# A change to a kernel

A Trainium2 kernel in Tile. Each change is traced through the code before it is run; then its result is given, and at the end why.

## The reference

~~~python
import numpy as np
def setup_inputs():
    batch, seq, dim = 32, 1024, 2048
    return {
        "grad_output": np.random.randn(batch, seq, dim).astype(np.float32),
    }
def reference(grad_output: np.ndarray) -> np.ndarray:
    return np.sum(grad_output, axis=(0, 1)).astype(np.float32)
import numpy as _np_drawn
_drawn = setup_inputs
def setup_inputs():
    _np_drawn.random.seed(23049383)
    return _drawn()
~~~

## The kernel

This version passes the check below.

~~~python
from contextlib import ExitStack
import concourse.bass as bass
import concourse.tile as tile
from concourse import bass_utils, mybir
from concourse._compat import with_exitstack
P = 128
SLOTS = 3
TILE = 8
TILES = 30
WIDE = 4
DIRECT = 13
LAST = (1, 1)
LOOPS = 9
LANES = 4
FILLER = 256
LEFT = ((0, 512, 1), (512, 512, 2), (1024, 512, 3))
RIGHT = ((1536, 256, 0), (1792, 256, 1))
@with_exitstack
def kernel_body(
    ctx: ExitStack,
    tc: tile.TileContext,
    grad_output: bass.AP,
    out: bass.AP,
):
    nc = tc.nc
    fp32 = mybir.dt.float32
    D = out.shape[-1]
    flat = grad_output.rearrange("b s d -> (b s) d")
    R = flat.shape[0]
    assert (1 + TILE * TILES + DIRECT + sum(LAST)) * P == R
    assert TILES == SLOTS * (LOOPS + 1) and (DIRECT - 1) % LANES == 0
    const_pool = ctx.enter_context(tc.tile_pool(name="const", bufs=1))
    psum_pool = ctx.enter_context(tc.tile_pool(name="psum", bufs=1, space=bass.MemoryType.PSUM))
    ring = const_pool.tile([P, SLOTS * TILE * D], fp32)
    head = const_pool.tile([P, D], fp32)
    ones = const_pool.tile([P, 1], fp32)
    warm = const_pool.tile([1, 1], fp32)
    res = head[0:1, :]
    psum = psum_pool.tile([P, 6 * 512], fp32)
    one, vec, end, used, mm, cp, done = (
        tc.alloc_semaphore(n) for n in ("one", "vec", "end", "used", "mm", "cp", "done")
    )
    head_in = tc.alloc_semaphore("head")
    slot_in = [tc.alloc_semaphore(f"slot{s}") for s in range(SLOTS)]
    row_in = [tc.alloc_semaphore(f"row{j}") for j in range(LANES + 1)]
    last_in = [tc.alloc_semaphore(f"last{i}") for i in range(2 * len(LAST))]
    def rows(at, m):
        return ring[:, at * D : (at + m) * D]
    at_row = 0
    loads = []
    def load(m, dst, lane, after=None, first=None, lo=0, hi=D):
        nonlocal at_row
        if first is None:
            first = at_row
            at_row += P * m
        src = flat[first : first + P * m].rearrange("(p m) d -> p m d", p=P)[:, :, lo:hi]
        loads.append((dst.rearrange("p (m d) -> p m d", m=m), src, lane, after))
    load(1, head[:], head_in)
    for k in range(TILES):
        s = k % SLOTS
        load(TILE, rows(s * TILE, TILE), slot_in[s], (vec, k - 2) if k >= SLOTS else None)
    load(1, rows(LANES, 1), row_in[LANES], (vec, TILES - 2))
    for i in range(DIRECT - 1):
        j = i % LANES
        load(1, rows(j, 1), row_in[j], (used, i - LANES + 1) if i >= LANES else (vec, TILES - 2))
    cut = RIGHT[0][0]
    final = []
    at = (SLOTS * TILE - WIDE) * D
    for lo, hi, pieces in ((0, cut, LEFT), (cut, D, RIGHT)):
        first = at_row
        for m in LAST:
            lane = last_in[len(final)]
            n = m * (hi - lo)
            load(m, ring[:, at : at + n], lane, (end, 1), first, lo, hi)
            final.append((at, m, lo, hi, pieces, lane))
            first += P * m
            at += n
    def issue(dst, src, lane, after):
        dma = nc.sync.dma_start(out=dst, in_=src)
        if after is not None:
            dma._wait_ge(*after)
        dma.then_inc(lane, 16)
    section = tc.tile_critical(no_gpsimd_drain=True)
    section.__enter__()
    for x in loads:
        issue(*x)
    nc.gpsimd.memset(ones[:], 1.0).then_inc(one, 1)
    def take(engine, lane):
        engine.wait_ge(lane, 16).then_inc(lane, -16)
    def vadd(at, other, n):
        return nc.vector.tensor_add(out=rows(at, n), in0=rows(at, n), in1=other)
    def settle():
        nc.vector.drain(fusable=False)
    def fold(at, n):
        return vadd(at, rows(at + n, n), n)
    def tile_sum(s):
        at, before = s * TILE, (s - 1) % SLOTS * TILE
        take(nc.vector, slot_in[s])
        settle()
        vadd(at, rows(before, WIDE), WIDE).then_inc(vec, 1)
        settle()
        return fold(at, WIDE)
    take(nc.vector, slot_in[0])
    fold(0, WIDE)
    nc.vector.wait_ge(head_in, 16)
    settle()
    vadd(0, head[:], 1)
    with nc.vector.Fori(0, LOOPS):
        for s in (1, 2, 0):
            tile_sum(s)
    tile_sum(1)
    tile_sum(2).then_inc(end, 1)
    at = (SLOTS - 1) * TILE
    settle()
    fold(at, 2)
    settle()
    fold(at, 1).then_inc(end, 1)
    sums = {}
    for b, (lo, n, g) in enumerate(LEFT + RIGHT):
        sums[lo] = psum[32 * g : 32 * g + 1, 512 * b : 512 * b + n]
    ready = {}
    def add(at, pieces, base=0, wait=None, used=None, start=False, stop=False):
        for lo, n, g in pieces:
            x = at + lo - base
            mat = nc.tensor.matmul(sums[lo], lhsT=ones[:], rhs=ring[:, x : x + n], start=start, stop=stop)
            if wait is not None:
                mat._wait_ge(*wait)
                wait = None
            if stop:
                mat.then_inc(mm, 1)
                ready[lo] = len(ready) + 1
        if used is not None:
            mat.then_inc(used, 1)
    nc.tensor.wait_ge(one, 1)
    add(LANES * D, LEFT + RIGHT, wait=(row_in[LANES], 16), start=True)
    with nc.tensor.Fori(0, (DIRECT - 1) // LANES):
        for j in range(LANES):
            take(nc.tensor, row_in[j])
            if FILLER:
                nc.tensor.matmul(
                    psum[0:1, 5 * 512 : 5 * 512 + FILLER], lhsT=ones[:], rhs=ring[:, j * D : j * D + FILLER], start=True, stop=True
                )
            add(j * D, LEFT + RIGHT, used=used)
    add((SLOTS - 1) * TILE * D, LEFT + RIGHT, wait=(end, 2))
    for f, (at, m, lo, hi, pieces, lane) in enumerate(final):
        for j in range(m):
            stop = f % len(LAST) == len(LAST) - 1 and j == m - 1
            add(at + j * (hi - lo), pieces, lo, wait=None if j else (lane, 16), stop=stop)
    nc.scalar.copy(out=warm[:], in_=ones[0:1, :])._wait_ge(one, 1)
    for k, (lo, n, g) in enumerate(LEFT + RIGHT):
        copy = nc.vector.tensor_copy if k % 2 else nc.scalar.copy
        copy(out=res[:, lo : lo + n], in_=sums[lo])._wait_ge(mm, ready[lo]).then_inc(cp, 1)
    nc.sync.dma_start(out=out[None, :], in_=res)._wait_ge(cp, len(ready)).then_inc(done, 16)
    section.__exit__(None, None, None)
    with tc.tile_critical(no_gpsimd_drain=True):
        nc.sync.wait_ge(done, 16)
_INS = ['grad_output']
_OUTS = [((2048,), 'float32')]
def kernel(**inputs):
    import numpy as _np
    import concourse.bacc as _bacc
    import concourse.tile as _tile
    from concourse import mybir as _mybir
    from concourse.bass_utils import run_bass_kernel_spmd as _run
    nc = _bacc.Bacc("TRN2", target_bir_lowering=False, num_devices=1)
    arrays, args = {}, []
    for name in _INS:
        a = _np.ascontiguousarray(inputs[name])
        if a.dtype.kind in "iu":
            a = a.astype(_np.int64)
        arrays[f"in_{name}_dram"] = a
        args.append(nc.dram_tensor(f"in_{name}_dram", a.shape, _mybir.dt.from_np(a.dtype), kind="ExternalInput").ap())
    for i, (shape, dtype) in enumerate(_OUTS):
        dt = _mybir.dt.from_np(_np.dtype(dtype))
        args.append(nc.dram_tensor(f"out_{i}_dram", shape, dt, kind="ExternalOutput").ap())
    with _tile.TileContext(nc) as tc:
        kernel_body(tc, *args)
    r = _run(nc, [arrays], core_ids=[0])
    got = tuple(r.results[0][f"out_{i}_dram"] for i in range(len(_OUTS)))
    return got[0]
~~~

## The check

Each version is built for the chip and then run in the instruction-level simulator with its race detector on. The run must end, and the outputs must be finite and agree with the reference within bounds. A version can fail by a data race, a semaphore race, a deadlock, NaN or inf, wrong values, a read of memory that it has not written, or a refusal by the build. The simulator fills memory that was never written with NaN and refuses most reads of bytes that still belong to an earlier tile. Tile gives a tile its slot at its first write; tiles of one tag take their slots in the order in which the code first writes them, while other ready work may be reordered; a deadlock over slots is found when the kernel is built.

## Change 1, to the kernel above

~~~diff
--- before.py
+++ after.py
@@ -6,10 +6,11 @@
 P = 128
 SLOTS = 3
 TILE = 8
+FIRST = 4
 TILES = 30
 WIDE = 4
-DIRECT = 13
-LAST = (1, 1)
+SINGLES = 9
+LAST = 2
 LOOPS = 9
 LANES = 4
 FILLER = 256
@@ -27,23 +28,21 @@
     D = out.shape[-1]
     flat = grad_output.rearrange("b s d -> (b s) d")
     R = flat.shape[0]
-    assert (1 + TILE * TILES + DIRECT + sum(LAST)) * P == R
-    assert TILES == SLOTS * (LOOPS + 1) and (DIRECT - 1) % LANES == 0
+    assert (1 + FIRST + TILE * TILES + SINGLES + LAST) * P == R
+    assert TILES == SLOTS * (LOOPS + 1) and SINGLES % LANES == 1
     const_pool = ctx.enter_context(tc.tile_pool(name="const", bufs=1))
     psum_pool = ctx.enter_context(tc.tile_pool(name="psum", bufs=1, space=bass.MemoryType.PSUM))
     ring = const_pool.tile([P, SLOTS * TILE * D], fp32)
     head = const_pool.tile([P, D], fp32)
     ones = const_pool.tile([P, 1], fp32)
     warm = const_pool.tile([1, 1], fp32)
-    res = head[0:1, :]
-    psum = psum_pool.tile([P, 6 * 512], fp32)
-    one, vec, end, used, mm, cp, done = (
-        tc.alloc_semaphore(n) for n in ("one", "vec", "end", "used", "mm", "cp", "done")
-    )
-    head_in = tc.alloc_semaphore("head")
+    seen = const_pool.tile([1, 1], fp32)
+    psum = psum_pool.tile([P, 3 * 512], fp32)
+    names = ("one", "zero", "vec", "step", "used", "mm", "cp", "done")
+    one, zero, vec, step, used, mm, cp, done = (tc.alloc_semaphore(n) for n in names)
     slot_in = [tc.alloc_semaphore(f"slot{s}") for s in range(SLOTS)]
     row_in = [tc.alloc_semaphore(f"row{j}") for j in range(LANES + 1)]
-    last_in = [tc.alloc_semaphore(f"last{i}") for i in range(2 * len(LAST))]
+    last_in = [tc.alloc_semaphore(f"last{i}") for i in range(2 * LAST)]
     def rows(at, m):
         return ring[:, at * D : (at + m) * D]
     at_row = 0
@@ -55,71 +54,81 @@
             at_row += P * m
         src = flat[first : first + P * m].rearrange("(p m) d -> p m d", p=P)[:, :, lo:hi]
         loads.append((dst.rearrange("p (m d) -> p m d", m=m), src, lane, after))
-    load(1, head[:], head_in)
+    head_load = nc.sync.dma_start(out=head[:], in_=flat[:P]).ins
+    at_row = P
+    load(FIRST, rows(0, FIRST), slot_in[0])
     for k in range(TILES):
-        s = k % SLOTS
-        load(TILE, rows(s * TILE, TILE), slot_in[s], (vec, k - 2) if k >= SLOTS else None)
-    load(1, rows(LANES, 1), row_in[LANES], (vec, TILES - 2))
-    for i in range(DIRECT - 1):
-        j = i % LANES
-        load(1, rows(j, 1), row_in[j], (used, i - LANES + 1) if i >= LANES else (vec, TILES - 2))
+        s = (k + 1) % SLOTS
+        load(TILE, rows(s * TILE, TILE), slot_in[s], (vec, k - 1) if k > 1 else None)
+    free = (vec, TILES - 1)
+    at = TILE
+    single_at = [at + LANES] + [at + j for j in range(LANES)]
+    for i in range(SINGLES):
+        j = 0 if i == 0 else 1 + (i - 1) % LANES
+        load(1, rows(single_at[j], 1), row_in[j], (used, i - LANES) if i > LANES else free)
+    at = (TILE + LANES + 1) * D
+    final = []
     cut = RIGHT[0][0]
-    final = []
-    at = (SLOTS * TILE - WIDE) * D
     for lo, hi, pieces in ((0, cut, LEFT), (cut, D, RIGHT)):
-        first = at_row
-        for m in LAST:
+        for j in range(LAST):
+            n = hi - lo
             lane = last_in[len(final)]
-            n = m * (hi - lo)
-            load(m, ring[:, at : at + n], lane, (end, 1), first, lo, hi)
-            final.append((at, m, lo, hi, pieces, lane))
-            first += P * m
+            load(1, ring[:, at : at + n], lane, free, at_row + j * P, lo, hi)
+            final.append((at, lo, pieces, lane, j == LAST - 1))
             at += n
-    def issue(dst, src, lane, after):
+    nc.vector.tensor_copy(out=seen[:], in_=head[0:1, 0:1])
+    section = tc.tile_critical(no_gpsimd_drain=True)
+    inner = section.__enter__()
+    tc.declare_no_dep(inner, head_load, reason="the vector engine, which alone reads the row, has waited for it")
+    for dst, src, lane, after in loads:
         dma = nc.sync.dma_start(out=dst, in_=src)
         if after is not None:
             dma._wait_ge(*after)
         dma.then_inc(lane, 16)
-    section = tc.tile_critical(no_gpsimd_drain=True)
-    section.__enter__()
-    for x in loads:
-        issue(*x)
     nc.gpsimd.memset(ones[:], 1.0).then_inc(one, 1)
     def take(engine, lane):
         engine.wait_ge(lane, 16).then_inc(lane, -16)
+    def settle():
+        nc.vector.drain(fusable=False)
     def vadd(at, other, n):
         return nc.vector.tensor_add(out=rows(at, n), in0=rows(at, n), in1=other)
-    def settle():
-        nc.vector.drain(fusable=False)
-    def fold(at, n):
-        return vadd(at, rows(at + n, n), n)
-    def tile_sum(s):
-        at, before = s * TILE, (s - 1) % SLOTS * TILE
-        take(nc.vector, slot_in[s])
-        settle()
-        vadd(at, rows(before, WIDE), WIDE).then_inc(vec, 1)
-        settle()
-        return fold(at, WIDE)
+    nc.vector.memset(psum[:, : 2 * 512], 0.0).then_inc(zero, 1)
     take(nc.vector, slot_in[0])
-    fold(0, WIDE)
-    nc.vector.wait_ge(head_in, 16)
-    settle()
     vadd(0, head[:], 1)
     with nc.vector.Fori(0, LOOPS):
         for s in (1, 2, 0):
-            tile_sum(s)
-    tile_sum(1)
-    tile_sum(2).then_inc(end, 1)
-    at = (SLOTS - 1) * TILE
+            at, before = s * TILE, (s - 1) % SLOTS * TILE
+            take(nc.vector, slot_in[s])
+            settle()
+            vadd(at, rows(before, WIDE), WIDE).then_inc(vec, 1)
+            settle()
+            vadd(at, rows(at + WIDE, WIDE), WIDE)
     settle()
-    fold(at, 2)
-    settle()
-    fold(at, 1).then_inc(end, 1)
+    n_vec, n_step = TILES - SLOTS, 0
+    height = WIDE
+    for s, to in ((1, 3), (2, 2), (0, 1)):
+        at, before = s * TILE, (s - 1) % SLOTS * TILE
+        take(nc.vector, slot_in[s])
+        add = vadd(at, rows(before, height), height).then_inc(vec, 1)
+        if n_step:
+            add._wait_ge(step, n_step)
+        n_vec += 1
+        after = (vec, n_vec)
+        height = TILE
+        while height > to:
+            n = min(height // 2, height - to)
+            height -= n
+            vadd(at, rows(at + height, n), n)._wait_ge(*after).then_inc(step, 1)
+            n_step += 1
+            after = (step, n_step)
+    summed = after
     sums = {}
-    for b, (lo, n, g) in enumerate(LEFT + RIGHT):
-        sums[lo] = psum[32 * g : 32 * g + 1, 512 * b : 512 * b + n]
-    ready = {}
-    def add(at, pieces, base=0, wait=None, used=None, start=False, stop=False):
+    for bank, pieces in enumerate((LEFT, RIGHT)):
+        for lo, n, g in pieces:
+            sums[lo] = psum[32 * g : 32 * g + 1, 512 * bank : 512 * bank + n]
+    n_mm = 0
+    def add(at, pieces, base=0, wait=None, start=False, stop=False):
+        nonlocal n_mm
         for lo, n, g in pieces:
             x = at + lo - base
             mat = nc.tensor.matmul(sums[lo], lhsT=ones[:], rhs=ring[:, x : x + n], start=start, stop=stop)
@@ -128,32 +137,39 @@
                 wait = None
             if stop:
                 mat.then_inc(mm, 1)
-                ready[lo] = len(ready) + 1
-        if used is not None:
-            mat.then_inc(used, 1)
+                n_mm += 1
+        return mat
     nc.tensor.wait_ge(one, 1)
-    add(LANES * D, LEFT + RIGHT, wait=(row_in[LANES], 16), start=True)
-    with nc.tensor.Fori(0, (DIRECT - 1) // LANES):
-        for j in range(LANES):
-            take(nc.tensor, row_in[j])
+    nc.tensor.wait_ge(zero, 1)
+    add(single_at[0] * D, LEFT + RIGHT, wait=(row_in[0], 16), start=True)
+    with nc.tensor.Fori(0, (SINGLES - 1) // LANES):
+        for at, lane in zip(single_at[1:], row_in[1:]):
+            take(nc.tensor, lane)
             if FILLER:
                 nc.tensor.matmul(
-                    psum[0:1, 5 * 512 : 5 * 512 + FILLER], lhsT=ones[:], rhs=ring[:, j * D : j * D + FILLER], start=True, stop=True
+                    psum[0:1, 2 * 512 : 2 * 512 + FILLER], lhsT=ones[:], rhs=rows(at, 1)[:, :FILLER], start=True, stop=True
                 )
-            add(j * D, LEFT + RIGHT, used=used)
-    add((SLOTS - 1) * TILE * D, LEFT + RIGHT, wait=(end, 2))
-    for f, (at, m, lo, hi, pieces, lane) in enumerate(final):
-        for j in range(m):
-            stop = f % len(LAST) == len(LAST) - 1 and j == m - 1
-            add(at + j * (hi - lo), pieces, lo, wait=None if j else (lane, 16), stop=stop)
+            add(at * D, LEFT + RIGHT).then_inc(used, 1)
+    add(0, LEFT + RIGHT, wait=summed)
+    for at, lo, pieces, lane, stop in final:
+        add(at, pieces, lo, wait=(lane, 16), stop=stop)
     nc.scalar.copy(out=warm[:], in_=ones[0:1, :])._wait_ge(one, 1)
-    for k, (lo, n, g) in enumerate(LEFT + RIGHT):
-        copy = nc.vector.tensor_copy if k % 2 else nc.scalar.copy
-        copy(out=res[:, lo : lo + n], in_=sums[lo])._wait_ge(mm, ready[lo]).then_inc(cp, 1)
-    nc.sync.dma_start(out=out[None, :], in_=res)._wait_ge(cp, len(ready)).then_inc(done, 16)
+    parts = []
+    at = 2 * TILE * D
+    for bank, (pieces, copy) in enumerate(((LEFT, nc.scalar.copy), (RIGHT, nc.vector.tensor_copy))):
+        n = pieces[0][1]
+        lo, hi = 32 * pieces[0][2], 32 * pieces[-1][2] + 32
+        ready = len(LEFT) if bank == 0 else n_mm
+        res = ring[lo:hi, at : at + n]
+        copy(out=res, in_=psum[lo:hi, 512 * bank : 512 * bank + n])._wait_ge(mm, ready).then_inc(cp, 1)
+        parts.append((pieces[0][0], n, len(pieces), ring[lo:hi:32, at : at + n]))
+        at += n
+    for i, (lo, n, g, res) in enumerate(parts):
+        dst = out[lo : lo + g * n].rearrange("(g n) -> g n", g=g)
+        nc.sync.dma_start(out=dst, in_=res)._wait_ge(cp, i + 1).then_inc(done, 16)
     section.__exit__(None, None, None)
     with tc.tile_critical(no_gpsimd_drain=True):
-        nc.sync.wait_ge(done, 16)
+        nc.sync.wait_ge(done, 32)
 _INS = ['grad_output']
 _OUTS = [((2048,), 'float32')]
 def kernel(**inputs):
~~~

### Trace

1. Hunks in order.
   - Constants: `FIRST = 4`, `SINGLES = 9`, `LAST = 2` replace `DIRECT` and the `LAST` tuple.
   - Asserts are rewritten. `seen` is added, `psum` shrinks to three banks, and the semaphores `zero` and `step` come in while `end` and `head` go.
   - Loads: the head row moves to a tracked DMA before the critical section, a four-row load goes to slot 0, tile k goes to slot (k+1)%3, and singles and last pieces go to slot 1.
   - A tracked copy to `seen` and a `declare_no_dep` surround the section's start.
   - Vector: a memset of PSUM banks 0 and 1, the loop inlined, and a tail on `vec`/`step` waits without drains.
   - Tensor: LEFT in bank 0, RIGHT in bank 1, filler in bank 2.
   - Output: one ScalarE copy and one VectorE copy into slot 2, two output DMAs on `cp`, and a final wait of 32 on `done`.

2. Rows: 1 + 4 + 240 + 9 + 2 = 256, times 128 is 32768 = R. TILES = 30 = 3·10, and 9 % 4 = 1. Before the last pieces `at_row` is 254·128, so the last loads take rows 254·128 and 255·128, once for columns 0..1536 and once for 1536..2048. Each input row is covered once.

3. SBUF: `ring` is 3·8·2048·4 = 196608 bytes and `head` 8192, 204800 together, plus three four-byte tiles with padding. About 208 KiB is usable on trn2, and padding three small tiles does not fill the roughly 8,000 bytes left. Three PSUM banks fit.

4. Ring reuse. Tile 0 goes to slot 1, tile 1 to slot 2, tile 2 to slot 0 after `vec` 1. `vec` 1 is rows 8..11 += rows 0..3, the last read of slot 0's first contents. Tile 3 to slot 1 waits for `vec` 2, where slot 2 takes rows 8..11. A middle tile, k = 14, goes to slot 0 after `vec` 13; adds 1, 4, 7, 10 and 13 read slot 0, so that fits. Tile 29 goes to slot 0 after `vec` 28, the first tail add, which reads slot 0. Each lane is decremented by `take` before the `vec` increment that permits its next load, so no lane collects two loads.

5. Loop ordering: is the fold of one slot finished before the next add reads it? The following `settle()` stands before that add, and another stands between the add and its fold. After the loop one more `settle()` closes the last fold.

6. Tail. The loop leaves `vec` at 27.
   - s=1: rows 8..11 += rows 0..3 gives `vec` 28. The fold of 4 waits for 28 and gives step 1; the fold of row 11 into row 8 gives step 2. Height is 3.
   - s=2: waits step 2, rows 16..18 += rows 8..10, `vec` 29. Folds of 4 and 2 give steps 3 and 4. Height is 2.
   - s=0: waits step 4, rows 0..1 += rows 16..17, `vec` 30. Folds of 4, 2 and 1 give steps 5, 6 and 7.
   The sum stands in row 0 and `summed` is (step, 7). The Trainium skill says that the per-op DRAIN does not protect a same-engine read after write (VectorE: DVE Perf Modes); here a semaphore wait stands before each dependent add.

7. Slot 1 reuse waits for `free` = (vec, 29). That add is the last reader of rows 8..10, and its step 2 wait covers both folds of slot 1. Singles occupy rows 12 and 8..11; last pieces start at 13·D and take 2·1536 + 2·512 = 4096 columns, ending at 15·D. No overlap with singles or slot 2.

8. Singles: i = 5..8 wait `used` 1..4. `used` rises on the last matmul of each `add`, with the filler of that row issued earlier and matmuls completing in program order. Two trips of four takes consume eight loads, and lane 0 serves i = 0. Counts close.

9. PSUM: LEFT is quadrants 1, 2, 3 of bank 0 and RIGHT quadrants 0, 1 of bank 1. The skill's PSUM page gives the zero region as bank × quadrant, so the five `start=True` matmuls do not clear one another's bits. The memset ends before any of them through `zero`. The filler has bank 2 alone. Partitions between the result rows hold the memset's zeros, so the wide copies read written memory.

10. Head row: who orders it with `vadd(0, head[:], 1)`? The copy into `seen` is on VectorE and Tile makes it wait for the DMA; `declare_no_dep` drops the section's own dependence. If the copy keeps its place ahead of the section on VectorE, the order holds. Whether the scheduler could move it behind the section cannot be read from the printed lines, so this stays a possible risk only.

11. Copies. `final` runs LEFT, LEFT(stop), RIGHT, RIGHT(stop), so `mm` is 3 after LEFT and 5 after RIGHT. ScalarE waits 3 and reads bank 0 while TensorE writes bank 1; VectorE waits 5 and reads bank 1. No bank is shared. Both write slot 2 at disjoint columns, 16·D..+512 and +512..+768; slot 2's last reader was `vec` 30, before step 7 and hence before `mm` 3. Operands start at partitions 32 and 0; the Trainium skill does not say whether a span of 96 partitions from 32 is refused.

12. Output semaphore. Both copies end in `.then_inc(cp, 1)`, one from ScalarE and one from VectorE. The DMAs use `_wait_ge(cp, i + 1)`: LEFT's waits for 1, RIGHT's for 2. Does anything make the first increment ScalarE's? Its copy needs `mm` 3 and VectorE's needs `mm` 5, which orders when each may start, not when they finish. ScalarE moves 512 elements per partition, VectorE 256, and no VectorE wait names ScalarE's copy. So `cp` = 1 may mean that only RIGHT is ready, and LEFT's DMA would then read `ring[32:128:32, 16D:16D+512]` while ScalarE still writes it. The former version waited for all five increments, which hid their order; this split exposes it. RIGHT's wait of 2 is sound, since it needs both.

13. Would timing in the simulator excuse it? A likely order, ScalarE first, may give right values, but the race detector looks at order, and the wait for 1 can be met by either of two unordered increments. The rest closes: destinations are 3·512 = 1536 and 2·256 = 512 elements, source partitions 32, 64, 96 and 0, 32 match the pieces' order, and `done` reaches 32 before the single wait for 32.

14. Ranking: the ambiguous `cp` wait is in the code on every schedule. Behind it stand a possible build refusal of the 96-partition operand and the placement of the `seen` copy, neither shown by the lines. Slots, counts and accumulation close. The forecast is a semaphore race on `cp`, at LEFT's output DMA.

Verdict before the run: it fails with a semaphore race (chance of passing: 12 in 100).

### Result

The version was refused by the build.

~~~text
AssertionError: TensorCopy input 0 (psum_66) accesses 96 partitions starting at partition 32; an SBUF/PSUM operand of a non-DMA instruction must start at partition 0 (up to 128 partitions), 64 (up to 64) or 32 or 96 (up to 32)
  line 193, in kernel: kernel_body(tc, *args)
  line 164, in kernel_body: copy(out=res, in_=psum[lo:hi, 512 * bank : 512 * bank + n])._wait_ge(mm, ready).then_inc(cp, 1)
~~~

## Trying a fix

The message names an input of 96 partitions from partition 32, at the copy of line 164. Step 11 left this operand open. `LEFT` places its results in quadrants 1, 2 and 3, so `lo` is 32·1 = 32 and `hi` is 32·3 + 32 = 128. A start at 32 allows at most 32 partitions. The change set it off by replacing one-row copies with `psum[lo:hi, ...]`; the `res` slice has the same span. `RIGHT` spans 0 to 64 and is allowed. Quadrants 0, 1 and 2 for `LEFT` give a legal span 0 to 96 and need no additional rows. Behind the refusal, step 12's fault stands: either copy can supply `cp` 1. Each output DMA needs its own copy's semaphore, which keeps the split store.

~~~diff
--- before.py
+++ after.py
@@ -15,5 +15,5 @@
 LANES = 4
 FILLER = 256
-LEFT = ((0, 512, 1), (512, 512, 2), (1024, 512, 3))
+LEFT = ((0, 512, 0), (512, 512, 1), (1024, 512, 2))
 RIGHT = ((1536, 256, 0), (1792, 256, 1))
 @with_exitstack
@@ -39,6 +39,7 @@
     seen = const_pool.tile([1, 1], fp32)
     psum = psum_pool.tile([P, 3 * 512], fp32)
-    names = ("one", "zero", "vec", "step", "used", "mm", "cp", "done")
-    one, zero, vec, step, used, mm, cp, done = (tc.alloc_semaphore(n) for n in names)
+    names = ("one", "zero", "vec", "step", "used", "mm", "done")
+    one, zero, vec, step, used, mm, done = (tc.alloc_semaphore(n) for n in names)
+    copied = [tc.alloc_semaphore(f"copied{i}") for i in range(2)]
     slot_in = [tc.alloc_semaphore(f"slot{s}") for s in range(SLOTS)]
     row_in = [tc.alloc_semaphore(f"row{j}") for j in range(LANES + 1)]
@@ -162,10 +163,10 @@
         ready = len(LEFT) if bank == 0 else n_mm
         res = ring[lo:hi, at : at + n]
-        copy(out=res, in_=psum[lo:hi, 512 * bank : 512 * bank + n])._wait_ge(mm, ready).then_inc(cp, 1)
+        copy(out=res, in_=psum[lo:hi, 512 * bank : 512 * bank + n])._wait_ge(mm, ready).then_inc(copied[bank], 1)
         parts.append((pieces[0][0], n, len(pieces), ring[lo:hi:32, at : at + n]))
         at += n
     for i, (lo, n, g, res) in enumerate(parts):
         dst = out[lo : lo + g * n].rearrange("(g n) -> g n", g=g)
-        nc.sync.dma_start(out=dst, in_=res)._wait_ge(cp, i + 1).then_inc(done, 16)
+        nc.sync.dma_start(out=dst, in_=res)._wait_ge(copied[i], 1).then_inc(done, 16)
     section.__exit__(None, None, None)
     with tc.tile_critical(no_gpsimd_drain=True):
~~~

Both wide copies now start at partition 0, with 96 and 64 partitions. `LEFT` and `RIGHT` share quadrants 0 and 1 but lie in different banks, so no start flag clears the other's bits. The memset covers the rows between results. Each output DMA waits for the one copy that fills its source, and `done` still reaches 32. The build stopped before the stepped slice `ring[lo:hi:32]`, yet a pass is likely. Chance of passing: 82 in 100.

The patched version passed the check.

The run confirms that the patched version builds and passes; it was not run on a chip. Moving `LEFT` cures the refusal. The `cp` split was not tested alone, so that hunk is not proven. "Each output DMA needs its own copy's semaphore" is too strong: RIGHT's wait for 2 was sound, and a wait for both copies would also have made LEFT's safe, at the price of its early store.

## Why change 1 failed

The rule that decides the case comes from the message: the start partition of a non-DMA operand limits its count, and only a start at 0 allows more than 64. Before the change each copy read one partition through `sums[lo]`, so it was never more than the limit, whichever quadrant it started in. The memset starts at partition 0 and covers both banks, so the span that replaces the refused one still reads written rows.

On a chip. The build refuses this version, so no program exists and nothing reaches a chip.

The trace in hindsight. Step 11 is where the forecast turned. It worked out the right operand and left open whether it is refused; step 14 then ranked it behind `cp`. The earlier kernel's one-partition copies gave no evidence for a wide span from 32. The new `lo, hi` line made start and length plain before the run, and a build refusal comes before any race.

The `cp` fault of steps 12 and 13 is unconfirmed, since no run reached it. By the code it is real: LEFT's DMA waits for 1, and the increment that the wait does not count is ordered neither after the wait nor after the counted one. `mm` orders only when each copy may start. In the patched version each DMA waits for its own copy's semaphore.

Step 6 said that a semaphore wait stands before each dependent add; the first tail add has no `step` wait and is ordered behind the loop's last fold by the `settle()` that step 5 names. Step 10's worry about `seen` led to nothing: those lines stand unchanged in the patched version.

To carry over. When a change merges one-partition accesses into a span over several quadrants, work out each engine operand's start and count: from 0 up to 128 partitions, from 64 up to 64, from 32 or 96 up to 32. Settle this before ranking any race, since the build checks it first.
